# Initial offset of one on three hand-over semaphores (dots, accumulator, stored output), with all their waits shifted, and dead code removed

A Trainium2 kernel in raw Bass, reviewed for correctness before it was run.

## The reference

~~~python
import jax, jax.numpy as jnp
from jax import lax
import numpy as np
D_MODEL = 1024
BATCH = 1
SEQ = 512
DEPTH = 2
N_MIXERS = 2
N_A_LAYERS = (DEPTH + 1) // 2
N_B_LAYERS = DEPTH // 2
RMS_EPS = 1e-6
GLA_HEADS = 4
GLA_DK = D_MODEL // 2 // GLA_HEADS
GLA_DV = D_MODEL // GLA_HEADS
GLA_GATE_RANK = 16
GLA_TAU = 16.0
GLA_CHUNK = 64
GLA_IN = 2 * GLA_HEADS * GLA_DK + 2 * GLA_HEADS * GLA_DV + GLA_GATE_RANK
SWA_HEAD_DIM = 64
SWA_Q_HEADS = D_MODEL // SWA_HEAD_DIM
SWA_KV_HEADS = 2
SWA_GROUP = SWA_Q_HEADS // SWA_KV_HEADS
SWA_WINDOW = 128
SWA_BLOCK = 128
ROPE_THETA = 500000.0
ROPE_DIM = SWA_HEAD_DIM // 4
SWA_IN = (SWA_Q_HEADS + 2 * SWA_KV_HEADS) * SWA_HEAD_DIM
PEER_HEADS = 8
PEER_N_KEYS = 128
PEER_N_EXPERTS = PEER_N_KEYS * PEER_N_KEYS
PEER_QDIM = 128
PEER_HALF = PEER_QDIM // 2
PEER_TOPK = 16
PEER_TOKEN_BLOCK = 128
kernel_name = "hybrid_gla_swa_peer_trunk"
def rms_norm(t, gain):
    t32 = t.astype(jnp.float32)
    y = t32 * lax.rsqrt(jnp.mean(t32 * t32, axis=-1, keepdims=True) + RMS_EPS)
    return (y * gain.astype(jnp.float32)).astype(t.dtype)
def gla_mixer(h, w_in, w_alpha, b_alpha, norm_gain, w_out):
    B, S, _ = h.shape
    H, dk, dv, C = GLA_HEADS, GLA_DK, GLA_DV, GLA_CHUNK
    proj = h @ w_in
    q, k, v, r, lr = jnp.split(proj, [H * dk, 2 * H * dk, 2 * H * dk + H * dv, 2 * H * dk + 2 * H * dv], axis=-1)
    log_a = jax.nn.log_sigmoid((lr @ w_alpha + b_alpha).astype(jnp.float32)) / GLA_TAU
    nc = S // C
    def to_chunks(t, d):
        return t.astype(jnp.float32).reshape(B, nc, C, H, d).transpose(1, 0, 3, 2, 4)
    qc = to_chunks(q, dk) * (dk ** -0.5)
    kc = to_chunks(k, dk)
    vc = to_chunks(v, dv)
    gc = to_chunks(log_a, dk)
    causal = jnp.tril(jnp.ones((C, C), dtype=bool))
    def step(state, xs):
        qb, kb, vb, gb = xs
        b = jnp.cumsum(gb, axis=-2)
        b_last = b[..., -1:, :]
        q_dec = qb * jnp.exp(b)
        k_inv = kb * jnp.exp(-b)
        attn = jnp.where(causal, jnp.einsum('bhid,bhjd->bhij', q_dec, k_inv), 0.0)
        o = jnp.einsum('bhij,bhjv->bhiv', attn, vb) + jnp.einsum('bhid,bhdv->bhiv', q_dec, state)
        k_fwd = kb * jnp.exp(b_last - b)
        state = jnp.exp(b_last[..., 0, :])[..., None] * state + jnp.einsum('bhjd,bhjv->bhdv', k_fwd, vb)
        return state, o
    s0 = jnp.zeros((B, H, dk, dv), jnp.float32)
    _, o = lax.scan(step, s0, (qc, kc, vc, gc))
    o = o.transpose(1, 0, 3, 2, 4).reshape(B, S, H, dv)
    o = rms_norm(o, norm_gain).reshape(B, S, H * dv)
    o = o * jax.nn.silu(r.astype(jnp.float32))
    return o.astype(h.dtype) @ w_out
def apply_partial_rotary(t, cos, sin):
    half = ROPE_DIM // 2
    t32 = t.astype(jnp.float32)
    x1, x2, rest = t32[..., :half], t32[..., half:ROPE_DIM], t32[..., ROPE_DIM:]
    rot = jnp.concatenate([x1 * cos - x2 * sin, x2 * cos + x1 * sin, rest], axis=-1)
    return rot.astype(t.dtype)
def swa_mixer(h, positions, w_in, b_in, q_gain, k_gain, sinks, w_out, b_out):
    B, S, _ = h.shape
    Hq, Hkv, G, hd, BLK = SWA_Q_HEADS, SWA_KV_HEADS, SWA_GROUP, SWA_HEAD_DIM, SWA_BLOCK
    proj = h @ w_in + b_in
    q, k, v = jnp.split(proj, [Hq * hd, (Hq + Hkv) * hd], axis=-1)
    q = rms_norm(q.reshape(B, S, Hq, hd), q_gain)
    k = rms_norm(k.reshape(B, S, Hkv, hd), k_gain)
    v = v.reshape(B, S, Hkv, hd)
    inv_freq = ROPE_THETA ** (-jnp.arange(0, ROPE_DIM, 2, dtype=jnp.float32) / ROPE_DIM)
    ang = positions.astype(jnp.float32)[..., None] * inv_freq
    cos, sin = jnp.cos(ang)[:, :, None, :], jnp.sin(ang)[:, :, None, :]
    q = apply_partial_rotary(q, cos, sin)
    k = apply_partial_rotary(k, cos, sin)
    nb = S // BLK
    qb = q.reshape(B, nb, BLK, Hkv, G, hd)
    def with_prev(t):
        t = t.reshape(B, nb, BLK, Hkv, hd)
        prev = jnp.pad(t[:, :-1], ((0, 0), (1, 0), (0, 0), (0, 0), (0, 0)))
        return jnp.concatenate([prev, t], axis=2)
    kk, vv = with_prev(k), with_prev(v)
    scores = jnp.einsum('bnqhgd,bnkhd->bhgnqk', qb, kk).astype(jnp.float32) * (hd ** -0.5)
    rel = jnp.arange(BLK)[:, None] + BLK - jnp.arange(2 * BLK)[None, :]
    band = (rel >= 0) & (rel < SWA_WINDOW)
    key_pos = jnp.arange(nb)[:, None] * BLK + jnp.arange(2 * BLK)[None, :] - BLK
    mask = band[None] & (key_pos >= 0)[:, None, :]
    scores = jnp.where(mask, scores, -jnp.inf)
    sink = sinks.astype(jnp.float32).reshape(Hkv, G)[None, :, :, None, None]
    m = jnp.maximum(scores.max(axis=-1), sink)
    p = jnp.exp(scores - m[..., None])
    denom = p.sum(axis=-1) + jnp.exp(sink - m)
    p = p / denom[..., None]
    o = jnp.einsum('bhgnqk,bnkhd->bnqhgd', p.astype(vv.dtype), vv).reshape(B, S, Hq * hd)
    return o @ w_out + b_out
def peer_ffn(h, w_q, sub_keys, u, v):
    B, S, D = h.shape
    T = B * S
    K, BLK = PEER_TOPK, PEER_TOKEN_BLOCK
    xt = h.reshape(T // BLK, BLK, D)
    def block(xb):
        q = (xb @ w_q).reshape(BLK, PEER_HEADS, PEER_QDIM)
        s1 = jnp.einsum('thd,hkd->thk', q[..., :PEER_HALF], sub_keys[:, 0]).astype(jnp.float32)
        s2 = jnp.einsum('thd,hkd->thk', q[..., PEER_HALF:], sub_keys[:, 1]).astype(jnp.float32)
        v1, i1 = lax.top_k(s1, K)
        v2, i2 = lax.top_k(s2, K)
        cand = (v1[..., :, None] + v2[..., None, :]).reshape(BLK, PEER_HEADS, K * K)
        sc, ci = lax.top_k(cand, K)
        e = jnp.take_along_axis(i1, ci // K, axis=-1) * PEER_N_KEYS + jnp.take_along_axis(i2, ci % K, axis=-1)
        g = jax.nn.softmax(sc, axis=-1)
        ue = u[e]
        ve = v[e]
        a = jax.nn.gelu(jnp.einsum('thkd,td->thk', ue, xb).astype(jnp.float32), approximate=False) * g
        return jnp.einsum('thk,thkd->td', a.astype(xb.dtype), ve)
    return lax.map(block, xt).reshape(B, S, D)
def setup_inputs(seed: int = 0) -> dict:
    key = jax.random.key(seed)
    ks = jax.random.split(key, 20)
    f32 = jnp.float32
    D = D_MODEL
    def w(k, shape, fan_in):
        return jax.random.normal(k, shape, f32) * (fan_in ** -0.5)
    def gain(k, shape):
        return 1.0 + 0.02 * jax.random.normal(k, shape, f32)
    return {
        "x": jax.random.normal(ks[0], (BATCH, SEQ, D), f32),
        "positions": jnp.broadcast_to(jnp.arange(SEQ, dtype=jnp.int32), (BATCH, SEQ)),
        "ln_mix": gain(ks[1], (DEPTH, D)),
        "ln_ffn": gain(ks[2], (DEPTH, D)),
        "gla_w_in": w(ks[3], (N_A_LAYERS, D, GLA_IN), D),
        "gla_w_alpha": w(ks[4], (N_A_LAYERS, GLA_GATE_RANK, GLA_HEADS * GLA_DK), GLA_GATE_RANK),
        "gla_b_alpha": 0.1 * jax.random.normal(ks[5], (N_A_LAYERS, GLA_HEADS * GLA_DK), f32),
        "gla_norm": gain(ks[6], (N_A_LAYERS, GLA_HEADS, GLA_DV)),
        "gla_w_out": w(ks[7], (N_A_LAYERS, GLA_HEADS * GLA_DV, D), GLA_HEADS * GLA_DV),
        "swa_w_in": w(ks[8], (N_B_LAYERS, D, SWA_IN), D),
        "swa_b_in": 0.02 * jax.random.normal(ks[9], (N_B_LAYERS, SWA_IN), f32),
        "swa_q_norm": gain(ks[10], (N_B_LAYERS, SWA_HEAD_DIM)),
        "swa_k_norm": gain(ks[11], (N_B_LAYERS, SWA_HEAD_DIM)),
        "swa_sinks": 0.5 * jax.random.normal(ks[12], (N_B_LAYERS, SWA_Q_HEADS), f32),
        "swa_w_out": w(ks[13], (N_B_LAYERS, SWA_Q_HEADS * SWA_HEAD_DIM, D), SWA_Q_HEADS * SWA_HEAD_DIM),
        "swa_b_out": 0.02 * jax.random.normal(ks[14], (N_B_LAYERS, D), f32),
        "peer_w_q": w(ks[15], (DEPTH, D, PEER_HEADS * PEER_QDIM), D),
        "peer_keys": w(ks[16], (DEPTH, PEER_HEADS, 2, PEER_N_KEYS, PEER_HALF), PEER_HALF),
        "peer_u": w(ks[17], (DEPTH, PEER_N_EXPERTS, D), D),
        "peer_v": w(ks[18], (DEPTH, PEER_N_EXPERTS, D), D),
    }
def reference(x, positions, ln_mix, ln_ffn, gla_w_in, gla_w_alpha, gla_b_alpha, gla_norm, gla_w_out,
              swa_w_in, swa_b_in, swa_q_norm, swa_k_norm, swa_sinks, swa_w_out, swa_b_out,
              peer_w_q, peer_keys, peer_u, peer_v):
    h = x
    for layer in range(DEPTH):
        j = layer // N_MIXERS
        hn = rms_norm(h, ln_mix[layer])
        if layer % N_MIXERS == 0:
            mix = gla_mixer(hn, gla_w_in[j], gla_w_alpha[j], gla_b_alpha[j], gla_norm[j], gla_w_out[j])
        else:
            mix = swa_mixer(hn, positions, swa_w_in[j], swa_b_in[j], swa_q_norm[j], swa_k_norm[j],
                            swa_sinks[j], swa_w_out[j], swa_b_out[j])
        h = h + mix
        h = h + peer_ffn(rms_norm(h, ln_ffn[layer]), peer_w_q[layer], peer_keys[layer], peer_u[layer], peer_v[layer])
    return h
_drawn_inputs = setup_inputs
def setup_inputs(seed=0):
    import zlib
    import numpy as np
    out = dict(_drawn_inputs(seed))
    spreads = {}
    factors = {'ln_ffn': 8.0,
     'gla_norm': 5.104,
     'swa_b_in': 3.134,
     'swa_q_norm': 8.0,
     'swa_k_norm': 8.0,
     'swa_sinks': 148.375,
     'swa_b_out': 3.37,
     'peer_w_q': 3.1,
     'peer_keys': 3.089,
     'peer_u': 3.403,
     'peer_v': 3.084}
    for name, (base, spread) in spreads.items():
        noise = np.random.default_rng([zlib.crc32(name.encode()), seed]).standard_normal(out[name].shape)
        drawn = base * np.exp(spread * noise) if base else spread * noise
        out[name] = __import__('jax').numpy.asarray(drawn.astype(out[name].dtype))
    for name, factor in factors.items():
        out[name] = (out[name] * factor).astype(out[name].dtype)
    return out
~~~

## The kernel before

This version passed the check below.

Parts that the change does not touch are left out, as marked.

~~~python
from contextlib import ExitStack
import numpy as np
import concourse.bass as bass
from concourse import mybir
F32 = mybir.dt.float32
U32 = mybir.dt.uint32
I32 = mybir.dt.int32
ALU = mybir.AluOpType
ACT = mybir.ActivationFunctionType
AX = mybir.AxisListType.X
P = 128
D = 1024
SEQ = 512
BLOCKS = SEQ // P
KT = D // P
EPS = 1e-6
HEADS_A, DK, DV, CHUNK, RANK, TAU = 4, 128, 256, 64, 16, 16.0
HEADS_Q, HEADS_KV, HD, WINDOW = 16, 2, 64, 128
GROUP = HEADS_Q // HEADS_KV
ROPE_HALF = HD // 4 // 2
THETA = 500000.0
HEADS_P, KEYS, HALF, TOPK = 8, 128, 64, 16
EXPERTS = KEYS * KEYS
PICKS = HEADS_P * TOPK
SLOTS = 8
ROUNDS = PICKS // SLOTS
STAGES = 2 * BLOCKS
STRIP = 256
STRIPS = (20, 13)
RESIDENT = 6
STREAMED = tuple(s - RESIDENT for s in STRIPS)
FREED = ([None, "v", None, None, None, "r", None, None, None, "y", None, "pq0", None, "pq1"],
         [None, None, "y", None, "pq0", None, "pq1"])
BEAT = 2
BEATS = PICKS // BEAT
SELECT_AT = {"out0": 36, "out1": 37, "out2": 39, "out3": 40, "x2": 42, "var2": 43, "h2": 44, "h2T": 45,
             "pq0": 47, "pq1": 48, "pqa": 50, "sca": 51, "pq2": 51, "pq3": 52, "pqb": 54, "scb": 55,
             "topa": 52, "cana": 54, "keya": 56, "topb": 58, "canb": 60, "keyb": 62}
AT = {
# ... lines 40 to 47 left out
LOWEST = -3.0e38
HIDDEN = -1e30
SELECT = {
# ... lines 51 to 54 left out
EVENTS = {
# ... lines 56 to 87 left out
class Steps:
    def __init__(self, eng, sem, passed):
        self.eng, self.sem, self.passed, self.n = eng, sem, passed, 0
    def restart(self):
        alone(self.eng, self.passed)
        self.eng.sem_clear(self.sem)
        self.n = 0
    def mark(self, ins):
        self.n += 1
        ins.then_inc(self.sem, 1)
    def settle(self):
        self.eng.wait_ge(self.sem, self.n)
    def __call__(self, ins):
        self.mark(ins)
        self.settle()
def build(nc, x, positions, gain_mix, gain_ffn, strips0, strips1, w_lr, w_alpha, b_alpha, gla_gain,
# ... lines 104 to 106 left out
    h1 = nc.dram_tensor("h1", [SEQ, D], F32, kind="Internal").ap()
    with ExitStack() as ctx:
        def sb(name, shape, dt=F32):
            return ctx.enter_context(nc.sbuf_tensor(name, shape, dt))
        def sem(name):
            return ctx.enter_context(nc.semaphore(name))
        ring = sb("ring", [P, SLOTS, 2 * D])
        pick_now = sb("pick_now", [P, 2, SLOTS], U32)
        pick = sb("pick", [P, BLOCKS * PICKS], U32)
        gate = sb("gate", [P, BLOCKS * PICKS])
        h_now = sb("h_now", [P, D])
        dots = sb("dots", [P, SLOTS])
# ... lines 119 to 121 left out
        y_sb = sb("y_sb", [P, D])
        resident = sb("resident", [P, RESIDENT, KT, STRIP])
        stream = sb("stream", [P, 2, KT, STRIP])
        arena = sb("arena", [P, 8192])
# ... lines 126 to 152 left out
        acc = ctx.enter_context(nc.psum_tensor("acc", [P, D], F32))
        ps = ctx.enter_context(nc.psum_tensor("ps", [P, 6, 512], F32))
# ... lines 155 to 157 left out
        started = sem("started")
        dotted = sem("dotted")
        gelued = sem("gelued")
        weighed = sem("weighed")
        diag_ready = sem("diag_ready")
        seeded = sem("seeded")
        acc_taken = sem("acc_taken")
        stored = sem("stored")
        h_taken = sem("h_taken")
        said = {"pe": sem("pe_said"), "act": sem("act_said"), "dve": sem("dve_said")}
# ... lines 168 to 172 left out
        bias_loaded = sem("bias_loaded")
        res_loaded = [sem(f"res_loaded{i}") for i in range(RESIDENT)]
        slot_loaded = [sem(f"slot_loaded{i}") for i in range(2)]
        strip_used = sem("strip_used")
        consts_loaded = sem("consts_loaded")
        keys_loaded = sem("keys_loaded")
# ... lines 179 to 182 left out
        N_CONST_LOADS = 7
        N_CONST_MADE = 15
        def area(lo, *dims):
            n = int(np.prod(dims))
            v = arena[:, lo:lo + n]
            if len(dims) == 2:
# ... lines 189 to 241 left out
        def before(prep):
            if isinstance(prep.p, int) and prep.layer == 1:
                return Prep("gla", BLOCKS - 1)
            return Prep(prep.kind, prep.p - 1)
        def weight(prep, n):
            if n < RESIDENT:
                return resident[:, n]
            return stream[:, (n - RESIDENT) % 2]
        def out0(prep):
            return 12 if prep.layer == 0 else 5
        def pq0(prep):
            return 16 if prep.layer == 0 else 9
        def beside(eng, anchor, half, prep_parts):
            per = SLOTS // BEAT
            done = 0
            def serve(until):
                nonlocal done
                while done < until:
                    r, beat = divmod(done, per)
                    if beat == 0 and until - done >= 2 * per:
                        n = (until - done) // per
                        alone(eng, anchor)
                        with eng.Fori(r, r + n) as rr:
                            half(rr, 0, per)
                        done += n * per
                    else:
                        n = min(per - beat, until - done)
                        half(r, beat, n)
                        done += n
            for beat in prep_parts:
                serve(beat)
            serve(BEATS)
        block = ctx.enter_context(nc.Block())
        @block.sync
        def _(sp):
            for dst, src in ((gmix[:], gain_mix), (wlr[:], w_lr), (balpha[:], b_alpha),
                             (ggla[:], gla_gain),
                             (gqk[:].rearrange("p a d -> p (a d)"), qk_gain.to_broadcast([P, 2 * HD])),
                             (sink[:], sinks.to_broadcast([P, HEADS_Q])), (posi[:], positions)):
                sp.dma_start(dst, src).then_inc(consts_loaded, 16)
            sp.dma_start(keysT[:], keys0).then_inc(keys_loaded, 16)
            def freed(prep, n):
                event = FREED[prep.layer][n]
                if event is None:
                    sp.wait_ge(strip_used, prep.strips_used(n))
                else:
                    said_by(sp, "pe", prep, event)
            def preps(prep):
                first = isinstance(prep.p, int)
                src = x if prep.layer == 0 else h1
                stage = prep.p + BLOCKS * prep.layer
                if not (first and prep.layer == 0):
                    sp.wait_ge(seeded, stage)
                if prep.layer == 1:
                    sp.wait_ge(stored, prep.p * 16 + 16)
                sp.dma_start(xc[:], src[bass.ds(prep.p * P, P), :]).then_inc(x_loaded, 16)
                if not (first and prep.layer == 0):
                    said_by(sp, "dve", before(prep), "experts1")
                if prep.layer == 0:
                    sp.dma_start(walpha, w_alpha).then_inc(small_loaded, 16)
                else:
                    sp.dma_start(bias_in, b_in).then_inc(small_loaded, 16)
                if first and prep.layer == 1:
                    said_by(sp, "pe", Prep("gla", BLOCKS - 1), "scores1")
                    sp.dma_start(keysT[:], keys1).then_inc(keys_loaded, 16)
                if first:
                    for n in range(RESIDENT):
                        sp.dma_start(resident[:, n].rearrange("p k c -> p (k c)"), strips[prep.layer][n])\
                          .then_inc(res_loaded[n], 16)
                for n in range(STREAMED[prep.layer]):
                    if n == STREAMED[prep.layer] - 5:
                        said_by(sp, "pe", prep, "oT")
                        sp.dma_start(ffn_gain, gain_ffn[prep.layer:prep.layer + 1, :].to_broadcast([P, D]))\
                          .then_inc(gain_loaded, 16)
                        if prep.layer == 1:
                            sp.dma_start(bias_out, b_out).then_inc(bias_loaded, 16)
                    if n >= 2:
                        freed(prep, n - 2)
                    elif not (first and prep.layer == 0):
                        last = STREAMED[before(prep).layer] - 1
                        freed(before(prep), last if last % 2 == n else last - 1)
                    sp.dma_start(stream[:, n % 2].rearrange("p k c -> p (k c)"),
                                 strips[prep.layer][RESIDENT + n]).then_inc(slot_loaded[n % 2], 16)
            def close(s, layer):
                sp.wait_ge(acc_taken, s * 2 + 2)
                dst = h1 if layer == 0 else out
                sp.dma_start(dst[bass.ds((s - layer * BLOCKS) * P, P), :], y_sb[:]).then_inc(stored, 16)
            preps(Prep("gla", 0))
            with sp.Fori(0, BLOCKS - 1) as s:
                preps(Prep("gla", s + 1))
                close(s, 0)
            preps(Prep("swa", 0))
            close(BLOCKS - 1, 0)
            with sp.Fori(BLOCKS, STAGES - 1) as s:
                preps(Prep("swa", s - (BLOCKS - 1)))
                close(s, 1)
            close(STAGES - 1, 1)
            sp.wait_ge(stored, 16 * STAGES)
        @block.gpsimd
        def _(pool):
            step = Steps(pool, own["pool"], passed["pool"])
            made = [0]
            def const(ins):
                made[0] += 1
                ins.then_inc(consts_made, 1)
                pool.wait_ge(consts_made, made[0])
            const(pool.memset(ident[:], 0.0))
            const(pool.affine_select(out=ident[:], in_=ident[:], compare_op=ALU.not_equal, fill=1.0, base=0,
                                     pattern=[[-1, P]], channel_multiplier=1))
            const(pool.memset(causal[:], 1.0))
            const(pool.affine_select(out=causal[:], in_=causal[:], compare_op=ALU.is_ge, fill=0.0, base=0,
                                     pattern=[[1, P]], channel_multiplier=-1))
            const(pool.memset(causal[0:CHUNK, CHUNK:P], 0.0))
            const(pool.memset(band[:, 0:P], HIDDEN))
            const(pool.memset(band[:, P:2 * P], 0.0))
            const(pool.affine_select(out=band[:, P:2 * P], in_=band[:, P:2 * P], compare_op=ALU.is_ge, fill=HIDDEN,
                                     base=0, pattern=[[-1, P]], channel_multiplier=1))
            const(pool.memset(ones[:], 1.0))
            const(pool.memset(scan_keep[:], 1.0))
            const(pool.memset(scan_keep[:].rearrange("p (c t) -> p c t", t=CHUNK)[:, :, 0:1], 0.0))
            const(pool.iota(iota16[:], [[1, TOPK]], base=0, channel_multiplier=0,
                            allow_small_or_imprecise_dtypes=True))
            const(pool.memset(attnT[:], 0.0))
            const(pool.memset(past[:], 0.0))
            for j in range(ROPE_HALF):
                f = float(np.float32(THETA) ** np.float32(-2.0 * j / (2 * ROPE_HALF)))
                last = pool.memset(invf[:, j:j + 1], f)
                if j < ROPE_HALF - 1:
                    step(last)
            const(last)
            assert made[0] == N_CONST_MADE
            for i in range(SLOTS):
                pool.memset(pick_now[:, 0, i:i + 1], 0).then_inc(used[i], 1)
            pool.memset(pick_now[:, 1, :], 0).then_inc(started, 1)
            def stage(s, prep, layer):
                for part in range(2):
# ... lines 378 to 380 left out
                    with pool.Fori(part * ROUNDS // 4, (part + 1) * ROUNDS // 4) as pair:
                        for half in range(2):
                            n = (base + pair) * 2 + half
                            step.restart()
                            step(pool.tensor_copy(
                                pick_now[:, half, :],
                                pick[:, bass.ds((base + pair) * (2 * SLOTS)
                                                + (half * SLOTS - layer * BLOCKS * PICKS), SLOTS)]))
                            for i in range(SLOTS):
                                pool.wait_ge(used[i], n + 1)
# ... lines 391 to 401 left out
            pool.affine_select(out=band[:, 0:P], in_=band[:, 0:P], compare_op=ALU.is_ge, fill=HIDDEN, base=-1,
                               pattern=[[1, P]], channel_multiplier=-1).then_inc(band_made, 1)
            with pool.Fori(BLOCKS, STAGES) as s:
                stage(s, Prep("swa", s - BLOCKS), 1)
        @block.vector
        def _(dve):
            step = Steps(dve, own["dve"], passed["dve"])
            def say(prep, event, ins):
                ins.then_inc(said["dve"], 1)
            def variance(prep, n, scale, event):
                v = stat[:, 1, 0:n]
# ... lines 413 to 500 left out
            def swa(prep, at):
# ... lines 502 to 505 left out
                NH = HEADS_Q + HEADS_KV
# ... lines 507 to 599 left out
            def choose(prep, at, part, heads):
# ... lines 601 to 656 left out
                    ef[:, 0, hs], best[:, hs], best[:, hs, 0:1].to_broadcast([P, n_h, TOPK]), ALU.subtract))
                yield at["key" + letter]
                step.mark(dve.tensor_scalar(ab[:, 0, hs], besti[:, hs], 4, None, ALU.logical_shift_right))
                step.mark(dve.tensor_scalar(ab[:, 1, hs], besti[:, hs], TOPK - 1, None, ALU.bitwise_and))
                step.settle()
                step(dve.tensor_copy(abf[:, :, hs], ab[:, :, hs]))
                said_by(dve, "act", prep, f"gexp{part}")
                step(dve.tensor_reduce(gsm[:, 0, hs], ef[:, 1, hs], AX, ALU.add))
                step(dve.reciprocal(gsm[:, 1, hs], gsm[:, 0, hs]))
                cols = bass.ds(prep.p * PICKS + part * (PICKS // 2), PICKS // 2)
                step(dve.tensor_tensor(
                    gate[:, cols].rearrange("p (h k) -> p h k", h=n_h), ef[:, 1, hs],
                    gsm[:, 1, hs].rearrange("p (h o) -> p h o", o=1).to_broadcast([P, n_h, TOPK]), ALU.mult))
                for half in range(2):
                    for h in heads:
                        step.mark(dve.tensor_tensor(
                            onehot[:, h % 4 * TOPK:(h % 4 + 1) * TOPK, :],
                            abf[:, half, h, :].rearrange("p (k o) -> p k o", o=1).to_broadcast([P, TOPK, TOPK]),
                            iota16[:].rearrange("p (o j) -> p o j", o=1).to_broadcast([P, TOPK, TOPK]),
                            ALU.is_equal))
                    step.settle()
                    for h in heads:
                        o = onehot[:, h % 4 * TOPK:(h % 4 + 1) * TOPK, :]
                        step.mark(dve.tensor_tensor(
                            o, o, topf[:, half * HEADS_P + h, :].rearrange("p (o j) -> p o j", o=1).to_broadcast(
                                [P, TOPK, TOPK]), ALU.mult))
                    step.settle()
                    step(dve.tensor_reduce(ef[:, half, hs].rearrange("p h k -> p (h k)"), onehot, AX,
                                           ALU.add))
                    if half == 0:
                        yield at["key" + letter] + 1
                step(dve.scalar_tensor_tensor(ef[:, 0, hs], ef[:, 0, hs], float(KEYS), ef[:, 1, hs], ALU.mult,
                                              ALU.add))
                say(prep, f"experts{part}", dve.tensor_copy(pick[:, cols],
                                                           ef[:, 0, hs].rearrange("p h k -> p (h k)")))
            def preps(prep):
                return (gla if prep.kind == "gla" else swa)(prep, AT[prep.kind])
            def take_h(s):
                if not (isinstance(s, int) and s == 0):
                    dve.wait_ge(dotted, s * PICKS)
                dve.tensor_copy(h_now[:], h_next[:]).then_inc(h_taken, 1)
                dve.wait_ge(h_taken, s + 1)
            def serve(s):
                def part(r, beat, n):
                    for i in range(beat * BEAT, (beat + n) * BEAT):
                        dve.wait_ge(got[i], (s * ROUNDS + r) * 16 + 16)
                        dve.tensor_tensor_reduce(ring[:, i, 0:D], ring[:, i, 0:D], h_now[:], 1.0, 0.0, ALU.mult,
                                                 ALU.add, dots[:, i:i + 1]).then_inc(dotted, 1)
                return part
            dve.wait_ge(consts_made, N_CONST_MADE)
            dve.wait_ge(consts_loaded, 16 * N_CONST_LOADS)
            step.restart()
            step(dve.tensor_copy(posf[:], posi[:]))
            for b in range(BLOCKS):
                step.mark(dve.tensor_scalar(angle[:, 0, b, :], invf[:], posf[:, b:b + 1], None, ALU.mult))
            step.settle()
            TWO_PI = 2.0 * np.pi
            c1 = 6.28125
            c2 = float(np.float32(TWO_PI - c1) - np.float32(TWO_PI - c1) % np.float32(2.0 ** -20))
            c3 = float(TWO_PI - c1 - c2)
            ROUND = 1.5 * 2.0 ** 23
            PI = 3.1415925
            for w, turn in ((1, 0.0), (2, 0.25)):
                a, k = angle[:, w], angle[:, 3]
                step(dve.tensor_scalar(k, angle[:, 0], 1.0 / TWO_PI, turn, ALU.mult, ALU.add))
                step(dve.tensor_scalar(k, k, ROUND, None, ALU.add))
                step(dve.tensor_scalar(k, k, ROUND, None, ALU.subtract))
                step(dve.scalar_tensor_tensor(a, k, -c1, angle[:, 0], ALU.mult, ALU.add))
                step(dve.scalar_tensor_tensor(a, k, -c2, a, ALU.mult, ALU.add))
                step(dve.scalar_tensor_tensor(a, k, -c3, a, ALU.mult, ALU.add))
                step(dve.tensor_scalar(a, a, turn * TWO_PI, PI, ALU.add, ALU.min))
                step(dve.tensor_scalar(a, a, -PI, None, ALU.max))
            dve.memset(dots[:], 0.0).then_inc(consts_dve, 1)
            dve.wait_ge(consts_dve, 1)
            dve.wait_ge(consts_act, 2)
            def stage(s, prep):
                take_h(s)
                beside(dve, passed["dve"], serve(s), preps(prep) if prep else ())
            for _ in preps(Prep("gla", 0)):
                pass
            with dve.Fori(0, BLOCKS - 1) as s:
                stage(s, Prep("gla", s + 1))
            stage(BLOCKS - 1, Prep("swa", 0))
            with dve.Fori(BLOCKS, STAGES - 1) as s:
                dve.wait_ge(band_made, 1)
                stage(s, Prep("swa", s - (BLOCKS - 1)))
            stage(STAGES - 1, None)
        @block.scalar
        def _(act):
            step = Steps(act, own["act"], passed["act"])
            def say(ins):
                ins.then_inc(said["act"], 1)
            def sqrt(prep, n, var_event):
                said_by(act, "dve", prep, var_event)
                say(act.activation(stat[:, 2, 0:n], stat[:, 1, 0:n], ACT.Sqrt))
            def turned(prep, event, gain=None, at=0):
                said_by(act, "pe", prep, event)
                if gain is None:
                    say(act.activation(actT[:].rearrange("p k t -> p (k t)"), two_banks(0, 1), ACT.Copy))
                    return
                for k in range(KT):
                    src = ps[:, at + k // 4, (k % 4) * P:(k % 4 + 1) * P]
                    scale = 1.0 if gain is None else gain[:, k:k + 1]
                    i = act.activation(actT[:, k, :], src, ACT.Copy, scale=scale)
                    if k < KT - 1:
                        step.mark(i)
                step.settle()
                say(i)
            def normed(prep, at):
                act.wait_ge(x_loaded, (prep.p + prep.layer * BLOCKS) * 16 + 16)
                say(act.activation(junk, xc[:], ACT.Square, accum_out=stat[:, 0, 0:1]))
                yield at["var"]
                sqrt(prep, 1, "var")
                yield at["hT"]
# ... lines 771 to 839 left out
                                           accum_out=mx[:, 2, 4 * g + j:4 * g + j + 1])
                        if j < 3:
                            step.mark(i)
                    step.settle()
                    say(i)
                    yield at[f"g{g}"] + 3
                    said_by(act, "pe", prep, f"pT{g}")
                    if g >= 2:
                        said_by(act, "pe", prep, f"o{g - 2}")
                    say(act.activation(s_pT[g % 2].rearrange("p k t -> p (k t)"), two_banks(2, 3), ACT.Copy))
                say(act.activation(mx[:, 1, :], mx[:, 1, :], ACT.Exp))
                yield at["oT"]
                turned(prep, "oT")
                yield from select(prep, at)
            def select(prep, at):
                yield at["x2"]
                said_by(act, "dve", prep, "x2")
                say(act.activation(junk, xc[:], ACT.Square, accum_out=stat[:, 0, 0:1]))
                yield at["var2"]
                sqrt(prep, 1, "var2")
                yield at["h2T"]
                turned(prep, "h2T")
                for b in range(2):
                    yield at["pq" + "ab"[b]]
                    said_by(act, "pe", prep, f"pq{b}")
                    say(act.activation(pqT[:, 4 * b:4 * b + 4, :], ps[:, 2 + b, :].rearrange(
                        "p (h t) -> p h t", h=4), ACT.Copy))
                for part in range(2):
                    yield at["key" + "ab"[part]] - 1
                    hs = slice(part * HEADS_P // 2, (part + 1) * HEADS_P // 2)
                    said_by(act, "dve", prep, f"gshift{part}")
                    say(act.activation(ef[:, 1, hs], ef[:, 0, hs], ACT.Exp))
            def preps(prep):
                return (gla if prep.kind == "gla" else swa)(prep, AT[prep.kind])
            def serve(s):
                def part(r, beat, n):
                    for i in range(beat * BEAT, (beat + n) * BEAT):
                        at = (s * ROUNDS + r) * SLOTS + i
                        act.wait_ge(dotted, at + 1)
                        act.activation(gelu[:, i:i + 1], dots[:, i:i + 1], ACT.Gelu).then_inc(gelued, 1)
                        act.wait_ge(gelued, at + 1)
                        col = (s * ROUNDS + r) * SLOTS + (i - layer[0] * BLOCKS * PICKS)
                        act.activation(coef[:, i:i + 1], gate[:, bass.ds(col, 1)], ACT.Copy,
                                       scale=gelu[:, i:i + 1]).then_inc(weighed, 1)
                        act.wait_ge(weighed, at + 1)
                        if i >= 4:
                            act.wait_ge(used[i - 4], s * ROUNDS + r + 2)
                        else:
                            act.wait_ge(used[i + 4], s * ROUNDS + r + 1)
                        act.activation(diag[:, i % 4, :], ident[:], ACT.Copy,
                                       scale=coef[:, i:i + 1]).then_inc(diag_ready, 1)
                return part
            def close(s):
                act.wait_ge(used[SLOTS - 1], s * ROUNDS + (ROUNDS + 1))
                if not (isinstance(s, int) and s == 0):
                    act.wait_ge(stored, s * 16)
                for b in range(2):
                    act.activation(y_sb[:, b * 512:(b + 1) * 512], acc[:, b * 512:(b + 1) * 512],
                                   ACT.Copy).then_inc(acc_taken, 1)
            def stage(s, prep):
                beside(act, passed["act"], serve(s), preps(prep) if prep else ())
                close(s)
            act.wait_ge(consts_dve, 1)
            for dst, w in ((sinb, 1), (cosb, 2)):
                act.activation(dst[:], angle[:, w].rearrange("p b j -> p (b j)"), ACT.Sin).then_inc(consts_act, 1)
            layer = [0]
            for _ in preps(Prep("gla", 0)):
                pass
            with act.Fori(0, BLOCKS - 1) as s:
                stage(s, Prep("gla", s + 1))
            stage(BLOCKS - 1, Prep("swa", 0))
            layer[0] = 1
            with act.Fori(BLOCKS, STAGES - 1) as s:
                stage(s, Prep("swa", s - (BLOCKS - 1)))
            stage(STAGES - 1, None)
        @block.tensor
        def _(pe):
            def say(ins):
                ins.then_inc(said["pe"], 1)
            def turn(src, at=0):
                for k in range(KT):
                    i = pe.transpose(ps[:, at + k // 4, (k % 4) * P:(k % 4 + 1) * P], src[:, k, :], ident[:])
                say(i)
            def strip(prep, n):
                if n < RESIDENT:
                    if isinstance(prep.p, int):
                        pe.wait_ge(res_loaded[n], 16 * (prep.layer + 1))
                else:
                    pe.wait_ge(slot_loaded[(n - RESIDENT) % 2], prep.slot_uses(n - RESIDENT) * 16)
                return weight(prep, n)
            def free(n, ins):
                if n >= RESIDENT:
                    ins.then_inc(strip_used, 1)
                return ins
            def left(prep, n, bank, side):
                w = strip(prep, n)
                for c in range(2):
                    for k in range(KT):
                        i = pe.matmul(ps[:, bank, (2 * side + c) * P:(2 * side + c + 1) * P],
                                      w[:, k, c * P:(c + 1) * P], actT[:, k, :], start=(k == 0),
                                      stop=(k == KT - 1))
                return i
            def right(prep, n, dst, bias=None):
                w = strip(prep, n)
                if bias is not None:
                    pe.matmul(dst, ones[0:1, :], bias, start=True, stop=False)
                for k in range(KT):
                    i = pe.matmul(dst, actT[:, k, :], w[:, k, :], start=(k == 0 and bias is None),
                                  stop=(k == KT - 1))
                return i
            def normed(prep, at):
                yield at["hT"]
                said_by(pe, "dve", prep, "h")
                if not (isinstance(prep.p, int) and prep.layer == 0):
                    said_by(pe, "dve", before(prep), "experts1")
                turn(hn)
            def gla(prep, at):
                yield from normed(prep, at)
                yield at["q0"]
                said_by(pe, "act", prep, "hT")
                left(prep, 0, 2, 0)
                yield at["q1"]
                say(left(prep, 1, 2, 1))
                for k in range(KT):
                    i = pe.matmul(ps[0:RANK, 4, 0:P], wlr[:, k, :], actT[:, k, :], start=(k == 0), stop=(k == KT - 1))
                say(i)
                yield at["k0"]
                left(prep, 2, 3, 0)
                yield at["k1"]
                say(left(prep, 3, 3, 1))
                said_by(pe, "act", prep, "lr")
                pe.wait_ge(small_loaded, (prep.p + prep.layer * BLOCKS) * 16 + 16)
# ... lines 972 to 975 left out
                for n in range(4):
                    yield at[f"v{n}"]
                    i = right(prep, 4 + n, two_banks(0, 1)[:, n * STRIP:(n + 1) * STRIP])
                    if 4 + n >= RESIDENT and n < 3:
                        used_up(i)
                say(i)
# ... lines 982 to 1021 left out
            def swa(prep, at):
# ... lines 1023 to 1073 left out
                yield from select(prep, at)
            def used_up(ins):
                ins.then_inc(strip_used, 1)
            def select(prep, at):
                n0 = out0(prep)
                for n in range(4):
                    yield at[f"out{n}"]
                    said_by(pe, "act", prep, "oT")
                    bias = bias_out[:, n * STRIP:(n + 1) * STRIP] if prep.layer else None
                    if prep.layer and n == 0:
                        pe.wait_ge(bias_loaded, prep.p * 16 + 16)
                    i = right(prep, n0 + n, two_banks(4, 5)[:, n * STRIP:(n + 1) * STRIP], bias)
                    if n0 + n >= RESIDENT and n < 3:
                        used_up(i)
                say(i)
                yield at["h2T"]
                said_by(pe, "dve", prep, "h2")
                turn(h_next[:].rearrange("p (k t) -> p k t", k=KT))
                yield at["pq0"]
                said_by(pe, "act", prep, "h2T")
                pe.wait_ge(keys_loaded, 16 * (prep.layer + 1))
                for b in range(2):
                    yield at[f"pq{2 * b}"]
                    used_up(left(prep, pq0(prep) + 2 * b, 2 + b, 0))
                    yield at[f"pq{2 * b + 1}"]
                    say(left(prep, pq0(prep) + 2 * b + 1, 2 + b, 1))
                    yield at["sc" + "ab"[b]]
                    said_by(pe, "act", prep, f"pq{b}")
                    for h in range(4 * b, 4 * b + 4):
                        for half in range(2):
                            rows = slice(half * HALF, (half + 1) * HALF)
                            i = pe.matmul(ps[:, 4 * half + b, (h % 4) * KEYS:(h % 4 + 1) * KEYS],
                                          pqT[rows, h, :], keysT[rows, h, :], start=True, stop=True)
                    say(i)
            def preps(prep):
                return (gla if prep.kind == "gla" else swa)(prep, AT[prep.kind])
            def serve(s):
                def part(r, beat, n):
                    for i in range(beat * BEAT, (beat + n) * BEAT):
                        pe.wait_ge(diag_ready, (s * ROUNDS + r) * SLOTS + (i + 1))
                        for b in range(2):
                            m = pe.matmul(acc[:, b * 512:(b + 1) * 512], diag[:, i % 4, :],
                                          ring[:, i, D + b * 512:D + (b + 1) * 512], start=False, stop=True,
                                          skip_group_check=True)
                        m.then_inc(used[i], 1)
                return part
            def seed(s, prep):
                if not (isinstance(s, int) and s == 0):
                    pe.wait_ge(acc_taken, s * 2)
                said_by(pe, "dve", prep, "x2")
                for b in range(2):
                    m = pe.matmul(acc[:, b * 512:(b + 1) * 512], ident[:], xc[:, b * 512:(b + 1) * 512],
                                  start=True, stop=True)
                m.then_inc(seeded, 1)
            def stage(s, mine, prep):
                seed(s, mine)
                beside(pe, passed["pe"], serve(s), preps(prep) if prep else ())
            pe.wait_ge(consts_made, N_CONST_MADE)
            pe.wait_ge(consts_loaded, 16 * N_CONST_LOADS)
            for _ in preps(Prep("gla", 0)):
                pass
            with pe.Fori(0, BLOCKS - 1) as s:
                stage(s, Prep("gla", s), Prep("gla", s + 1))
            stage(BLOCKS - 1, Prep("gla", BLOCKS - 1), Prep("swa", 0))
            with pe.Fori(BLOCKS, STAGES - 1) as s:
                stage(s, Prep("swa", s - BLOCKS), Prep("swa", s - (BLOCKS - 1)))
            stage(STAGES - 1, Prep("swa", BLOCKS - 1), None)
def in_strips(w):
    n = w.shape[1] // STRIP
    return w.reshape(KT, P, n, STRIP).transpose(2, 1, 0, 3).reshape(n, P, KT * STRIP)
def kernel(x, positions, ln_mix, ln_ffn, gla_w_in, gla_w_alpha, gla_b_alpha, gla_norm, gla_w_out, swa_w_in, swa_b_in,
           swa_q_norm, swa_k_norm, swa_sinks, swa_w_out, swa_b_out, peer_w_q, peer_keys, peer_u, peer_v):
    from concourse import bacc
    from concourse.bass_utils import run_bass_kernel_spmd
    a = {k: np.asarray(v) for k, v in dict(
        x=x, positions=positions, ln_mix=ln_mix, ln_ffn=ln_ffn, w_in=gla_w_in, w_alpha=gla_w_alpha,
        b_alpha=gla_b_alpha, norm=gla_norm, w_out=gla_w_out, sw_in=swa_w_in, sb_in=swa_b_in, qn=swa_q_norm,
        kn=swa_k_norm, sinks=swa_sinks, sw_out=swa_w_out, sb_out=swa_b_out, wq=peer_w_q, keys=peer_keys,
        u=peer_u, v=peer_v).items()}
    wide = HEADS_A * (2 * DK + 2 * DV)
    keys = a["keys"].transpose(0, 2, 4, 1, 3).reshape(2, P, HEADS_P, KEYS)
    arrays = {
        "in_x": a["x"][0],
        "in_positions": a["positions"][0].reshape(BLOCKS, P).T,
        "in_gain_mix": a["ln_mix"].reshape(2, KT, P).transpose(2, 0, 1),
        "in_gain_ffn": a["ln_ffn"],
        "in_strips0": np.concatenate([in_strips(w) for w in (a["w_in"][0][:, :wide], a["w_out"][0], a["wq"][0])]),
# ... lines 1161 to 1176 left out
    args = [nc.dram_tensor(k, v.shape, mybir.dt.from_np(v.dtype), kind="ExternalInput").ap()
            for k, v in arrays.items()]
    out = nc.dram_tensor("out_0", [SEQ, D], F32, kind="ExternalOutput").ap()
# ... lines 1180 to 1183 left out
~~~

## The change

The stage loops have registers as trip counters, so the `isinstance(s, int) and s == 0` guards never apply and the first trip waits for a count of zero. The change gives `dotted`, `acc_taken` and `stored` a starting count of one with `sem_inc` and raises every wait on them by one. Each trip, the first included, then runs the same wait on a positive count. The unused helper `free` on the tensor engine is dropped as well.

~~~diff
--- before.py
+++ after.py
@@ -292,9 +292,9 @@
                 stage = prep.p + BLOCKS * prep.layer
                 if not (first and prep.layer == 0):
                     sp.wait_ge(seeded, stage)
                 if prep.layer == 1:
-                    sp.wait_ge(stored, prep.p * 16 + 16)
+                    sp.wait_ge(stored, prep.p * 16 + 17)
                 sp.dma_start(xc[:], src[bass.ds(prep.p * P, P), :]).then_inc(x_loaded, 16)
                 if not (first and prep.layer == 0):
                     said_by(sp, "dve", before(prep), "experts1")
                 if prep.layer == 0:
@@ -322,9 +322,9 @@
                         freed(before(prep), last if last % 2 == n else last - 1)
                     sp.dma_start(stream[:, n % 2].rearrange("p k c -> p (k c)"),
                                  strips[prep.layer][RESIDENT + n]).then_inc(slot_loaded[n % 2], 16)
             def close(s, layer):
-                sp.wait_ge(acc_taken, s * 2 + 2)
+                sp.wait_ge(acc_taken, s * 2 + 3)
                 dst = h1 if layer == 0 else out
                 sp.dma_start(dst[bass.ds((s - layer * BLOCKS) * P, P), :], y_sb[:]).then_inc(stored, 16)
             preps(Prep("gla", 0))
             with sp.Fori(0, BLOCKS - 1) as s:
@@ -335,9 +335,9 @@
             with sp.Fori(BLOCKS, STAGES - 1) as s:
                 preps(Prep("swa", s - (BLOCKS - 1)))
                 close(s, 1)
             close(STAGES - 1, 1)
-            sp.wait_ge(stored, 16 * STAGES)
+            sp.wait_ge(stored, 16 * STAGES + 1)
         @block.gpsimd
         def _(pool):
             step = Steps(pool, own["pool"], passed["pool"])
             made = [0]
@@ -691,10 +691,9 @@
                                                            ef[:, 0, hs].rearrange("p h k -> p (h k)")))
             def preps(prep):
                 return (gla if prep.kind == "gla" else swa)(prep, AT[prep.kind])
             def take_h(s):
-                if not (isinstance(s, int) and s == 0):
-                    dve.wait_ge(dotted, s * PICKS)
+                dve.wait_ge(dotted, s * PICKS + 1)
                 dve.tensor_copy(h_now[:], h_next[:]).then_inc(h_taken, 1)
                 dve.wait_ge(h_taken, s + 1)
             def serve(s):
                 def part(r, beat, n):
@@ -728,8 +727,9 @@
                 step(dve.tensor_scalar(a, a, -PI, None, ALU.max))
             dve.memset(dots[:], 0.0).then_inc(consts_dve, 1)
             dve.wait_ge(consts_dve, 1)
             dve.wait_ge(consts_act, 2)
+            dve.sem_inc(dotted, 1)
             def stage(s, prep):
                 take_h(s)
                 beside(dve, passed["dve"], serve(s), preps(prep) if prep else ())
             for _ in preps(Prep("gla", 0)):
@@ -874,9 +874,9 @@
             def serve(s):
                 def part(r, beat, n):
                     for i in range(beat * BEAT, (beat + n) * BEAT):
                         at = (s * ROUNDS + r) * SLOTS + i
-                        act.wait_ge(dotted, at + 1)
+                        act.wait_ge(dotted, at + 2)
                         act.activation(gelu[:, i:i + 1], dots[:, i:i + 1], ACT.Gelu).then_inc(gelued, 1)
                         act.wait_ge(gelued, at + 1)
                         col = (s * ROUNDS + r) * SLOTS + (i - layer[0] * BLOCKS * PICKS)
                         act.activation(coef[:, i:i + 1], gate[:, bass.ds(col, 1)], ACT.Copy,
@@ -890,16 +890,17 @@
                                        scale=coef[:, i:i + 1]).then_inc(diag_ready, 1)
                 return part
             def close(s):
                 act.wait_ge(used[SLOTS - 1], s * ROUNDS + (ROUNDS + 1))
-                if not (isinstance(s, int) and s == 0):
-                    act.wait_ge(stored, s * 16)
+                act.wait_ge(stored, s * 16 + 1)
                 for b in range(2):
                     act.activation(y_sb[:, b * 512:(b + 1) * 512], acc[:, b * 512:(b + 1) * 512],
                                    ACT.Copy).then_inc(acc_taken, 1)
             def stage(s, prep):
                 beside(act, passed["act"], serve(s), preps(prep) if prep else ())
                 close(s)
+            act.sem_inc(acc_taken, 1)
+            act.sem_inc(stored, 1)
             act.wait_ge(consts_dve, 1)
             for dst, w in ((sinb, 1), (cosb, 2)):
                 act.activation(dst[:], angle[:, w].rearrange("p b j -> p (b j)"), ACT.Sin).then_inc(consts_act, 1)
             layer = [0]
@@ -926,12 +927,8 @@
                         pe.wait_ge(res_loaded[n], 16 * (prep.layer + 1))
                 else:
                     pe.wait_ge(slot_loaded[(n - RESIDENT) % 2], prep.slot_uses(n - RESIDENT) * 16)
                 return weight(prep, n)
-            def free(n, ins):
-                if n >= RESIDENT:
-                    ins.then_inc(strip_used, 1)
-                return ins
             def left(prep, n, bank, side):
                 w = strip(prep, n)
                 for c in range(2):
                     for k in range(KT):
@@ -1117,10 +1114,9 @@
                                           skip_group_check=True)
                         m.then_inc(used[i], 1)
                 return part
             def seed(s, prep):
-                if not (isinstance(s, int) and s == 0):
-                    pe.wait_ge(acc_taken, s * 2)
+                pe.wait_ge(acc_taken, s * 2 + 1)
                 said_by(pe, "dve", prep, "x2")
                 for b in range(2):
                     m = pe.matmul(acc[:, b * 512:(b + 1) * 512], ident[:], xc[:, b * 512:(b + 1) * 512],
                                   start=True, stop=True)
~~~

## The check

The check is the build for the chip, then a run in the instruction-level simulator with its race detector on. The run must end, and the outputs must be finite and agree with the reference within bounds. The ways it can end:

A. it passes
B. a data race: two accesses to the same memory (SBUF, PSUM or DRAM) that nothing orders, a PSUM bank conflict among them
C. a semaphore race: a wait that different increments can meet, or an increment or clear that is not ordered with a wait and can change what the wait sees
D. deadlock or hang: instructions wait on each other for ever, whether the build finds the cycle, the simulator stops, or the run times out
E. NaN or inf turns up in an output or on the way
F. wrong values: finite, but they differ from the reference by more than the check allows
G. a read of memory that was never written or still holds another tile's data, or an access out of bounds
H. the build refuses the kernel: no space, an operand or instruction that the hardware rules do not allow, or a check of the builder such as low-precision accumulation
I. the chip stops the program with an error

## The review, before the run

The edit moves no data and changes no shapes, indices or arithmetic. The risk lies in semaphore counts, in who makes the extra increment, and in whether any wait was left on the old scale.

**`dotted`.** `dve.sem_inc(dotted, 1)` runs before the prologue preparation and before any `tensor_tensor_reduce`.
- Each stage adds PICKS = 128, so `take_h(s)` finds 128s + 1 after s stages, matching `dve.wait_ge(dotted, s * PICKS + 1)`. At s = 0 the engine's own earlier `sem_inc` meets it.
- The scalar engine needs the increment of dot `at`, which is number `at + 1`. With the offset that is `at + 2`, as written. Left at `at + 1`, it would have read `dots` one slot early.
- The top value is 8·128 + 1 = 1025. `got[i]` already reaches 2048, so range is no concern.

**`acc_taken`.** `act.sem_inc(acc_taken, 1)` precedes everything else on the scalar engine, and each `close` adds two.
- `seed(s)` waits for 2s + 1, meaning both copies of stage s−1 are done; for s = 0 it needs only the offset. The scalar engine waits for nothing before its `sem_inc`, so no cycle arises.
- SP's `close(s)` waits for 2s + 3, meaning both halves of `y_sb` for stage s are written. At s = 0 this is 3 = 1 + 2. One copy alone gives 2, which does not pass.

**`stored`.** This deserves the least trust: one semaphore now takes +1 from the scalar engine and +16 from each SP DMA. The Trainium skill's page on DMA advises a dedicated semaphore that is zero at first DMA use, with waits in multiples of 16. Here it starts at 1 and waits are 16k + 1.
- `act.wait_ge(stored, s * 16 + 1)` protects `y_sb`. Store s is issued only after this stage's copies, so at most s stores can have contributed. The count 16s + 1 therefore requires all of them.
- At s = 0 no store can be in flight, so a partial DMA increment cannot meet the wait for 1.
- `sp.wait_ge(stored, prep.p * 16 + 17)` requires rows p of `h1` to be stored: 1 + 16(p+1). Later stores may already be issued. Each is issued after `acc_taken`, which follows the scalar engine's wait for every earlier store, so a younger store cannot fill in for an older one.
- The final wait is 16·8 + 1 = 129, exactly the total.
- The `sem_inc` precedes the first store: scalar program order, the wait for 1, the copies, `acc_taken` ≥ 3, then the DMA. Increments from the two sources are therefore ordered.

Precedent for an offset from another agent: `pool.memset(pick_now[:, 0, i:i + 1], 0).then_inc(used[i], 1)` seeds a semaphore that the tensor engine then increments. That version passed, so mixed sources are not refused as such. A mix of engine and DMA has no precedent in the visible code. A builder or simulator rule against it would be the likeliest failure.

**Buffer reuse.** `h_now` is still overwritten only after all dots of the previous stage. `acc` is reseeded only after both copies. `y_sb` is rewritten only after its store. `h1` is read only after its store. None of these orders is weaker than before.

**Removed guards.** Every `stage` call with a Python integer uses BLOCKS−1 or STAGES−1. Integer zero never occurred, so the guards were dead.

**Removed `free`.** No visible tensor-engine code calls it; the v, out and pq strips use `used_up`. The omitted r section could only break the build if it still called `free`. The explicit `used_up` style around it makes that unlikely.

**`sem_inc` itself.** It acts as a starting credit, not a completion signal, so dispatch-time firing is harmless. `sem_clear` is already used on engines; `sem_inc` appears in no visible line of the old code.

**Omitted lines.** A wait on one of the three semaphores there, kept on the old scale, would pass one increment early. The shown producers and consumers form complete pairs, so none appears to be missing.

Numerics are untouched.

Chances: A 68%, B 3%, C 10%, D 4%, E 1%, F 1%, G 1%, H 11%, I 1%.

Forecast: A

## The result

The version passed the check.

## Which parts matter

Each of these was run through the same check:

- the change without its part at lines 326 to 339 (from `sp.wait_ge(acc_taken, s * 2 + 2)`) of the kernel before: failed with a data race ("RaceCondition: Single-core race (core 0) / READ(y_sb) without proper synchronization with prior op WRITE(y_sb) which is Activation instruction #466, but this READ is only synchronized with Activation instructions through #465. The current op is SDMA packets on HWDGE queue of SP (qSPDynamicHW) engines 0,1,2,3,4,5,6,7,8,9,10,11,12,13,14,15 (#48 on engine 0). / Prior Instruction I-5530 : ACT Activation out=[dt.float32@y_sb_set+512:[[1024, 128], [1, 512]]] in=[dt.float32@acc_set+512:[[1024, 128], [1, 512]], 0, 1, 0] func=ActivationFunctionType.Copy  update:S")
- the change without its part at lines 695 to 732 (from `if not (isinstance(s, int) and s == 0):`) of the kernel before: deadlocked ("DeadlockException: Deadlock detected! / simulate(): machine quiescent with 50 timeline(s) still parked — deadlock: /   core 0 I-12156: parked on DeviceAcquire { device: Engine { engine: Activation, component: WAIT_STAGE }, role: OTHER, parts: DeviceParts { mask: 65535, mode: 0 } }")
- the change without its part at lines 894 to 902 (from `if not (isinstance(s, int) and s == 0):`) of the kernel before: deadlocked ("DeadlockException: Deadlock detected! / simulate(): machine quiescent with 8 timeline(s) still parked — deadlock: /   core 0 I-12062: parked on SemWait { wait: SyncWait { sync_type: semaphore, id: 122, ant_name: Some("seeded"), wait_mode: sem_ge_reg, wait_value: None, wait_reg: Some("SP_tmp_101") }, receive_overhead_ns: 0 }")

## Why

The change passes because each of the three credits is given once, early, and every wait shown on those semaphores is raised by exactly one. The same increments therefore release the same waits as before.

**`acc_taken`, store side.** `act.sem_inc(acc_taken, 1)` runs first on the scalar engine, and `close` adds one per half of `y_sb`. Stage s is fully copied at 1 + 2s + 2, which is SP's `sp.wait_ge(acc_taken, s * 2 + 3)`. With the old `s * 2 + 2`, the credit plus the first half is enough. The run without that part shows this: the store reads `y_sb` while the write of `y_sb_set+512` is unordered with it, "only synchronized with Activation instructions through #465" where #466 was needed. That run also kept the old final wait of `16 * STAGES`, but the reported race is on `y_sb`.

**`acc_taken`, seed side.** PE's `seed(s)` comes before its `serve(s)` and now waits for 2s + 1. At s = 0 only the credit can meet it. The scalar engine's first real increment lies in `close`, behind `act.wait_ge(used[SLOTS - 1], s * ROUNDS + (ROUNDS + 1))`. That count needs PE matmuls that come after the seed.

Without the scalar part, PE waits in `seed` for an increment from `close`, and `close` waits for PE matmuls later in PE's code. The run deadlocked, with a register-valued wait on `seeded` parked. That fits SP, whose first loop trip waits for `seeded` to reach 1, the increment at the end of the blocked `seed`. Placing `act.sem_inc` ahead of any scalar wait keeps this cycle open.

**`dotted`.** `dve.sem_inc(dotted, 1)` precedes `take_h(0)` in the same stream, so 128·0 + 1 is met. The scalar engine's `act.wait_ge(dotted, at + 2)` is met by dot number `at + 1` plus the credit. Without the vector part the wait lags one dot. At the latest, the last dot asks for 1023 + 2 = 1025, and the vector engine gives 8·128 = 1024 with none after it. That run deadlocked. The printed part of its message names only the Activation wait stage, so the trip at which it stopped is not settled.

**`stored`.** This one has two sources: +1 from the scalar engine and +16 per store. Stores are serialised. The scalar engine waits for `s * 16 + 1` before it rewrites `y_sb`, and SP issues store s only after those copies. At most s stores can then have contributed, so 16s + 1 needs all of them complete. A younger store cannot fill in for an older one in `sp.wait_ge(stored, prep.p * 16 + 17)`. The final wait, 16·8 + 1 = 129, equals the total.

Had the final wait kept its old value, the credit could have stood in for the last of the last store's sixteen increments. The `h1` wait has slack: SP reaches it for rows p behind the `close` of stage p + 2, whose copies wait for `stored` at 16(p + 2) + 1, more than the old or the new value asks. The `h1` wait left alone at `+ 16` was not run, and neither was the final wait alone.

**Guards and `free`.** No visible call passes the Python integer 0 to `take_h`, `close` or `seed`, so the removed tests changed no emitted wait. The kernel builds without `free`, so nothing that the build reaches still calls it.

The evidence does not separate the two scalar credits: one run removed both. The parked `seeded` wait and the cycle above point to the `acc_taken` credit. That the `stored` credit is needed follows from counting, since the final 129 exceeds 128.

## On a chip

The Trainium skill's page on DMA gives as a rule a dedicated semaphore that must be 0 at first DMA use, with waits on multiples of 16; `stored` now starts at 1 from the scalar engine and is waited on at 16k + 1. The simulator accepted this, but it departs from that rule, and nothing shown says what a chip does then.

## The review in hindsight

The forecast was right. The deciding step was the count of each semaphore against every shown wait, with the offset put in. "One copy alone gives 2, which does not pass" is exactly the slip that the run with the old SP waits turned into a race on `y_sb`. "The scalar engine waits for nothing before its `sem_inc`, so no cycle arises" concerns the credits whose absence deadlocked another run.

On `stored`, the review correctly argued that each store is issued behind the previous one's completion, so partial increments cannot mix. Its main worry, a rule against mixing an engine increment with DMA increments on one semaphore, was not borne out in this check. It treated the `dotted` offset mainly as a danger of reading early if the wait were too low. It did not count the opposite slip, raised waits without the credit, which leaves 1024 increments against a wait for 1025 and did deadlock.

## What to carry to other kernels

When a semaphore gets a starting credit that is ordered ahead of its other increments, a wait on it keeps its meaning if it moves by the same amount. A wait left low can be met one increment early, here a race on the second half of `y_sb`, and waits raised without the credit can deadlock, as two runs here did. Check that the credit is issued before any wait on its own engine that could depend on it. For a semaphore that DMAs also increment, the rule cited above asks for a start of 0, which such a credit breaks. Where one is present, check that each wait counts the credit and that transfers are serialised or the wait takes the total of all in flight, since the credit or a younger transfer could otherwise stand in for the last parts of an older one.
